# A change to a kernel

A Trainium2 kernel in Tile for eight cores. Each change is traced through the code before it is run; then its result is given, and at the end why.

## The inputs

From the reference program:

~~~python
D_MODEL = 1024
BATCH = 1
SEQ = 256
DEPTH = 1
MEM_LEN = 256
MOBA_HEADS = 8
MOBA_HEAD_DIM = 64
MOBA_BLOCK = 256
MOBA_TOPK = 3
MOBA_Q_CHUNK = 32
RET_HEADS = 4
RET_QK_DIM = 128
RET_V_DIM = 128
RET_CHUNK = 128
ROPE_BASE = 10000.0
MEM_HEADS = 4
MEM_HEAD_DIM = 128
REL_BUCKETS = 32
REL_MAX_DIST = 2048
D_FF = 2816
CONV_WIDTH = 3
EPS = 1e-6
NEG_INF = -1e30
MOBA_W = MOBA_HEADS * MOBA_HEAD_DIM
RET_QK_W = RET_HEADS * RET_QK_DIM
RET_V_W = RET_HEADS * RET_V_DIM
MEM_W = MEM_HEADS * MEM_HEAD_DIM
IN_SIZES = (MOBA_W, MOBA_W, MOBA_W, RET_QK_W, RET_QK_W, RET_V_W, RET_V_W, MEM_W, D_MODEL, D_MODEL, D_MODEL)
IN_SPLIT_AT = tuple(int(s) for s in np.cumsum(IN_SIZES)[:-1])
D_IN = int(sum(IN_SIZES))
kernel_name = "hybrid_moba_retention_memory_block"
_drawn_inputs = setup_float32
def setup_float32(seed: int = 0) -> dict:
    key = jax.random.key(0)
    ks = jax.random.split(key, 18)
    f32 = jnp.float32
    L = DEPTH
    def dense(k, shape, fan_in):
        return jax.random.normal(k, shape, f32) * fan_in ** -0.5
    def gain(k, shape):
        return 1.0 + 0.02 * jax.random.normal(k, shape, f32)
    return {
        "x": jax.random.normal(ks[0], (BATCH, SEQ, D_MODEL), f32),
        "mem": jax.random.normal(ks[1], (BATCH, MEM_LEN, D_MODEL), f32),
        "g_mix": gain(ks[2], (L, D_MODEL)),
        "w_in": dense(ks[3], (L, D_MODEL, D_IN), D_MODEL),
        "rel_bias": 0.5 * jax.random.normal(ks[4], (REL_BUCKETS, MOBA_HEADS), f32),
        "ret_gn_gain": gain(ks[5], (L, RET_V_W)),
        "g_mem": gain(ks[6], (L, D_MODEL)),
        "w_mem_kv": dense(ks[7], (L, D_MODEL, 2 * MEM_W), D_MODEL),
        "w_br_attn": dense(ks[8], (L, MOBA_W, D_MODEL), MOBA_W),
        "w_br_ret": dense(ks[9], (L, RET_V_W, D_MODEL), RET_V_W),
        "w_br_mem": dense(ks[10], (L, MEM_W, D_MODEL), MEM_W),
        "w_out": dense(ks[11], (L, D_MODEL, D_MODEL), D_MODEL),
        "g_ffn": gain(ks[12], (L, D_MODEL)),
        "w_up": dense(ks[13], (L, D_MODEL, 2 * D_FF), D_MODEL),
        "conv_w": dense(ks[14], (L, CONV_WIDTH, 2 * D_FF), CONV_WIDTH),
        "conv_b": 0.02 * jax.random.normal(ks[15], (L, 2 * D_FF), f32),
        "w_down": dense(ks[16], (L, D_FF, D_MODEL), D_FF),
        "g_final": gain(ks[17], (D_MODEL,)),
    }
def setup_float32(seed=0):
    import zlib
    import numpy as np
    out = dict(_drawn_inputs(seed))
    spreads = {}
    factors = {'g_mix': 3.677,
     'ret_gn_gain': 7.899,
     'g_mem': 8.0,
     'g_ffn': 13.132,
     'conv_b': 12.597,
     'g_final': 8.229,
     'rel_bias': 2.822}
    for name, (base, spread) in spreads.items():
        noise = np.random.default_rng([zlib.crc32(name.encode()), seed]).standard_normal(out[name].shape)
        drawn = base * np.exp(spread * noise) if base else spread * noise
        out[name] = jnp.asarray(drawn.astype(out[name].dtype))
    for name, factor in factors.items():
        out[name] = (out[name] * factor).astype(out[name].dtype)
    return out
def setup_inputs():
    return {k: jnp.asarray(v).astype(jnp.bfloat16) for k, v in setup_float32(0).items()}
~~~

## The kernel

This version passes the check below. Parts that the changes do not touch are left out, as marked.

~~~python
import math
import numpy as np
import ml_dtypes
import concourse.bass as bass
from concourse import mybir
from concourse.libnrt import PhysicalAddress, get_dma_mask_from_physical, logical_to_physical_core_id
BF = mybir.dt.bfloat16
F32 = mybir.dt.float32
F32R = mybir.dt.float32r
U16 = mybir.dt.uint16
AF = mybir.ActivationFunctionType
OP = mybir.AluOpType
AX = mybir.AxisListType
EPS = 1e-6
GROUP = [list(range(8))]
def input_shard_spec():
    r8 = ("core_a", "core_b", "hbm")
    pair8 = ("core_b", "hbm", "core_a")
    return {
        "rel_bias": (None, r8),
        "w_br_attn": (None, None, pair8),
        "w_br_ret": (None, None, pair8),
        "w_br_mem": (None, None, pair8),
        "w_out": (None, None, r8),
        "g_ffn": (None, r8),
        "w_down": (None, None, r8),
        "g_final": (r8,),
    }
def _bf(a):
    return np.ascontiguousarray(np.asarray(a, np.float32).astype(ml_dtypes.bfloat16))
# ... lines 31 to 56 left out
def kernel(tc, ins, outs):
# ... lines 58 to 63 left out
    SYNC = mybir.DependencyInfo(mybir.DependencyClass.Sync, mybir.DependencyReason.DATA)
    def after(one, first):
        tc.add_manual_dep(one.ins, first.ins.name, SYNC)
    w_in = ins["w_in"][0]
    w_kv = ins["w_mem_kv"][0]
    from contextlib import ExitStack
    with ExitStack() as st:
        st.enter_context(tc.manual_schedule())
        cp = st.enter_context(tc.sbuf_pool(name="cp", bufs=1))
        wk = st.enter_context(tc.sbuf_pool(name="wk", bufs=2))
        pst = st.enter_context(tc.psum_pool(name="pst", bufs=2))
        psm = st.enter_context(tc.psum_pool(name="psm", bufs=5))
        psz = st.enter_context(tc.psum_pool(name="psz", bufs=1))
        def T(shape, dt, name, pool=cp):
            return pool.tile(shape, dt, name=name)
        def PT(name):
            return pst.tile([128, 1024], BF, name=name, tag="tp")
        def PM(name):
            return psm.tile([128, 512], F32, name=name, tag="mm")
        HALF = [slice(0, 128), slice(128, 256)]
# ... lines 84 to 89 left out
        gm = T([128, 2, 8], BF, "gm")
        nc.sync.dma_start(out=x_sb[0][:], in_=ins["x"][0, 0:128, :])
        nc.scalar.dma_start(out=x_sb[1][:], in_=ins["x"][0, 128:256, :])
        warm = T([128, 512], BF, "warm")
        nc.vector.memset(warm[:], 0.0)
# ... lines 95 to 97 left out
        nc.scalar.activation(hot[:], warm[:, 0:1], AF.Exp)
        nc.gpsimd.dma_start(out=relx[0:32, :], in_=ins["rel_bias"][:, :])
        nc.gpsimd.dma_start(out=oneh[:], in_=onehot_d[:])
        nc.gpsimd.dma_start(out=gm[:, 0, :], in_=ins["g_mix"][0].rearrange("(p k) -> p k", k=8))
        for half, step, base in ((ident, -1, 0), (flip, 1, -127)):
            nc.gpsimd.affine_select(
                out=half, in_=half, compare_op=OP.not_equal, fill=1.0, base=base, pattern=[[step, 128]], channel_multiplier=1
            )
        def keep_warm(n):
            wps = PM("wps")
            while n > 0:
                w = min(n, 4) * 128
                nc.tensor.matmul(wps[:, 0:w], lhsT=warm[:, 0:128], rhs=warm[:, 0:w], start=True, stop=True)
                n -= 4
        pid = nc.partition_id()
        keep_warm(14)
        is_ret = pid < 4
        role = pid // 4
        head = pid % 4
        def wload(dst, src, cond=None):
            kw = {} if cond is None else dict(cond=cond)
            return nc.sync.dma_start(out=dst, in_=src, **kw)
        def pk(w):
            return w.rearrange("(p k) c -> p k c", k=8)
        wa = T([128, 8, 3, 64], BF, "wa")
        for s in range(2):
            wload(wa[:, :, s, :], pk(w_in[:, bass.ds(pid * 64 + 512 * s, 64)]))
        m_sb = [T([128, 1024], BF, f"m{m}") for m in range(2)]
        for m in range(2):
            wload(m_sb[m][:], ins["mem"][0, HALF[m], :], role)
        wload(gm[:, 1, :], ins["g_mem"][0].rearrange("(p k) -> p k", k=8), role)
        wq = T([128, 8, 128], BF, "wq")
        wload(wq[:], pk(w_in[:, bass.ds(pid * 128 + role * 1536 + 1536, 128)]))
        rot = T([128, 512], BF, "rot")
        wload(rot[0:64, :], rot_d[:], is_ret)
        wkr = T([128, 8, 128], BF, "wkr")
        wvr = T([128, 8, 128], BF, "wvr")
        wgr = T([128, 8, 128], BF, "wgr")
        wkm = T([128, 8, 128], BF, "wkm")
        wvm = T([128, 8, 128], BF, "wvm")
        dec = T([128, 256], BF, "dec")
        wload(wkr[:], pk(w_in[:, bass.ds(head * 128 + 2048, 128)]), is_ret)
        km_load = wload(wkm[:], pk(w_kv[:, bass.ds(head * 128, 128)]), role)
        wload(wvr[:], pk(w_in[:, bass.ds(head * 128 + 2560, 128)]), is_ret)
        wload(wvm[:], pk(w_kv[:, bass.ds(head * 128 + 512, 128)]), role)
        wload(dec[:], dec_d[bass.ds(head, 1), :, :].rearrange("o p f -> (o p) f"), is_ret)
        wload(wgr[:], pk(w_in[:, bass.ds(head * 128 + 3072, 128)]), is_ret)
        wload(wa[:, :, 2, :], pk(w_in[:, bass.ds(pid * 64 + 1024, 64)]))
        wz = T([128, 4, 3, 256], BF, "wz")
        for b in range(3):
            wload(wz[:, :, b, :], pk(w_in[:, bass.ds(head * 256 + 4096 + 1024 * b, 256)])[:, bass.ds(role * 4, 4), :])
        wba = T([128, 4, 128], BF, "wba")
        wload(wba[:], ins["w_br_attn"][0].rearrange("(p h) c -> p h c", h=4))
        wbr = T([128, 8, 128], BF, "wbr")
        wload(wbr[0:64, :, :], ins["w_br_ret"][0].rearrange("(p h) c -> p h c", h=8))
        wload(wbr[64:128, :, :], ins["w_br_mem"][0].rearrange("(p h) c -> p h c", h=8))
        wu = T([128, 8, 704], BF, "wu")
        def uload(s, k0, n):
            dst, col, w = (slice(0, 352), 0, 352) if s == 0 else (slice(384, 704), 2816, 320)
            return wload(
                wu[:, k0 : k0 + n, dst],
                ins["w_up"][0][k0 * 128 : (k0 + n) * 128, bass.ds(pid * 352 + col, w)].rearrange("(k p) c -> p k c", p=128),
            )
        def uload_rest():
            return wload(wu[:, :, 352:384], ins["w_up"][0][:, bass.ds(pid * 352 + 2816 + 320, 32)].rearrange("(k p) c -> p k c", p=128))
        ya_all = [T([128, 4, 128], BF, f"ya_all{m}") for m in range(2)]
        yr_all = [T([128, 8, 128], BF, f"yr_all{m}") for m in range(2)]
        mg_all = [T([128, 8, 128], BF, f"mg_all{m}") for m in range(2)]
        h_all = T([128, 2, 8, 128], BF, "h_all")
        ss_all = [T([128, 128], BF, f"ss_all{m}") for m in range(2)]
        a_all = [[T([128, n, 128], BF, f"a_all{m}{i}") for i, n in enumerate((8, 8, 6))] for m in range(2)]
        f_all = [T([128, 8, 132], U16, f"f_all{m}") for m in range(2)]
        z_got = [T([128, 256], BF, f"z_got{b}") for b in range(3)]
        cc = st.enter_context(
            tc.collective(
                replica_groups=GROUP,
                shared_outs=[t[:] for t in (*ya_all, *yr_all, *mg_all, h_all, *(t[0:32, :] for t in ss_all), *a_all[0], *a_all[1], *f_all, *z_got)],
                sems=21,
            )
        )
        sems = list(cc.sems)
        def send(dst, src, pat, **sizes):
            s = sems.pop(0)
            inc = cc.remote_dma_broadcast_einops(dst, src, remote_sem=s, repeat=pat, sizes=sizes or None)
            return (s, inc, dst), cc.last_trigger
        def recv(h):
            cc.wait_inc(h[0], h[1], acquire=[h[2]])
        for t in ss_all:
            nc.vector.memset(t[32:64, :], 0.0)
            nc.vector.memset(t[64:128, :], 0.0)
# ... lines 188 to 201 left out
        ident32 = T([128, 128], F32, "ident32")
        nc.gpsimd.tensor_copy(ident32[:], ident)
        def rsqrt_cols(dst, src):
            nc.gpsimd.tensor_scalar(dst, src, EPS, None, OP.add)
            nc.gpsimd.tensor_tensor(dst, dst, mhalf[:, 0 : src.shape[1]], OP.pow)
        def row_diag(col, nm):
            dg = T([128, 128], F32R, nm)
            nc.vector.tensor_scalar(dg[:], ident32[:], col, None, OP.mult)
            return dg
        def square(src, m, ss):
            junk = wk.tile([128, 1024], BF, name="junk")
            nc.scalar.activation(junk[:], src[m][:], AF.Square, scale=1.0 / 32.0, accum_out=ss[:, m : m + 1])
        def transpose_tiles():
            return [PT("tp"), PT("tp")] + [psm.tile([128, 1024], BF, name="tq", tag="mm") for _ in range(2)]
        def transposed(tps, src, m):
            for q in range(4):
                for k2 in range(2):
                    nc.tensor.transpose(
                        tps[q][:, k2 * 256 + m * 128 : k2 * 256 + m * 128 + 128],
                        src[m][:].rearrange("t (p k) -> t k p", k=8)[:, q * 2 + k2, :],
                        ident,
                    )
        def gained(dstT, tps, gi, k, on_act=False):
            src = tps[k // 2][:, (k % 2) * 256 : (k % 2) * 256 + 256]
            if on_act:
                nc.scalar.activation(dstT[:, k, :], src, AF.Copy, scale=gm32[:, gi, k : k + 1])
            else:
                nc.vector.tensor_scalar(dstT[:, k, :], src, gm32[:, gi, k : k + 1], None, OP.mult)
        def row_scale(rps, dg, rbc):
            for m in range(2):
                nc.tensor.matmul(rps[:, HALF[m]], lhsT=onesq[:], rhs=dg[m][:], start=True, stop=True)
            nc.scalar.activation(rbc[:], rps[:, 0:256], AF.Copy)
        def proj_T(ps, w, xt):
            for k in range(8):
                nc.tensor.matmul(ps, lhsT=w(k), rhs=xt[:, k, :], start=(k == 0), stop=(k == 7))
        def proj_N(ps, w, xt, m):
            for k in range(8):
                nc.tensor.matmul(ps, lhsT=xt[:, k, HALF[m]], rhs=w(k), start=(k == 0), stop=(k == 7))
# ... lines 240 to 245 left out
        transposed(xtp, x_sb, 0)
        bps = PM("bps")
        nc.tensor.matmul(bps[0:1, 0:384], lhsT=relx[:], rhs=oneh[:], start=True, stop=True)
        brow = T([1, 384], BF, "brow")
        brow_done = nc.scalar.activation(brow[:], bps[0:1, 0:384], AF.Copy)
        transposed(xtp, x_sb, 1)
        rsqrt_cols(xrs[:], xss[:])
        toep = T([128, 256], BF, "toep")
        b0 = brow[:]
        nc.gpsimd.dma_start(out=toep[:], in_=bass.AP(tensor=b0.tensor, offset=b0.offset, ap=[list(b0.ap[0]), [1, 128], [1, 256]]))
        after(km_load, brow_done)
        for k in (4, 0, 1, 2, 3):
            gained(xT, xtp, 0, k)
        for k in (6, 7, 5):
            gained(xT, xtp, 0, k, True)
        keep_warm(8)
        xdg = [row_diag(xrs[:, m : m + 1], f"xdg{m}") for m in range(2)]
        xbc = T([128, 256], F32, "xbc")
        qT = T([64, 256], BF, "qT")
        kT = T([64, 256], BF, "kT")
        def moba_qk_proj(split=True):
            qk = PM("qk")
            for j, k in enumerate((4, 6, 0, 7, 1, 2, 5, 3)):
                nc.tensor.matmul(qk[:, 0:256], lhsT=wa[:, k, 0:2, :], rhs=xT[:, k, :], start=(j == 0), stop=(j == 7))
                if split and j == 5:
                    row_scale(PM("xrp"), xdg, xbc)
            return qk
        def moba_qk_evac(qk):
            nc.vector.scalar_tensor_tensor(qT[:], qk[0:64, 0:256], 0.125, xbc[0:64, :], OP.mult, OP.mult)
            nc.vector.tensor_tensor(kT[:], qk[64:128, 0:256], xbc[64:128, :], OP.mult)
        va = T([128, 2, 64], BF, "va")
        pn = T([128, 384], BF, "pn")
        pT = T([128, 384], BF, "pT")
        yaT = T([64, 256], BF, "yaT")
        yT = [T([128, 128], BF, f"yT{m}") for m in range(2)]
        qT2 = T([128, 512], BF, "qT2")
        vr = T([128, 2, 128], BF, "vr")
        tz = T([128, 3, 256], BF, "tz")
        gn = T([128, 1], BF, "gn")
        cw = T([9, 352], BF, "cw")
        def small_loads():
            nc.gpsimd.dma_start(out=cw[8:9, 0:128], in_=ins["g_ffn"][0].rearrange("(o c) -> o c", o=1))
            cwv = ins["conv_w"][0].rearrange("r (s c) -> s r c", s=2)
            for s in range(2):
                nc.gpsimd.dma_start(out=cw[s * 3 : s * 3 + 3, :], in_=cwv[s, :, bass.ds(pid * 352, 352)])
            nc.gpsimd.dma_start(out=cw[6:8, :], in_=ins["conv_b"].rearrange("o (s c) -> (o s) c", s=2)[:, bass.ds(pid * 352, 352)])
        def moba_v():
            vps = PM("vps")
            for m in range(2):
                proj_N(vps[:, m * 64 : m * 64 + 64], lambda k: wa[:, k, 2, :], xT, m)
            return vps
        def moba_vcopy(vps):
            for m in range(2):
                nc.scalar.activation(va[:, m, :], vps[:, m * 64 : m * 64 + 64], AF.Copy, scale=xrs[:, m : m + 1])
        def moba_s(m):
            s = PM("s")
            n = 128 * (m + 1)
            nc.tensor.matmul(s[:, 0:n], lhsT=qT[:, HALF[m]], rhs=kT[:, 0:n], start=True, stop=False)
            nc.tensor.matmul(s[:, 0:128], lhsT=toep[:, HALF[m]], rhs=flip, start=False, stop=(m == 0))
            if m == 1:
                nc.tensor.matmul(s[:, 128:256], lhsT=toep[:, 0:128], rhs=flip, start=False, stop=True)
            return s
        def softmax_a(ps, n, scale, nm):
            mx = T([128, 1], F32, nm + "mx")
            nc.vector.reduce_max(mx[:], ps, axis=AX.X, negate=True)
            if scale is not None:
                nc.vector.tensor_scalar(mx[:], mx[:], scale, None, OP.mult)
            sm = T([128, 1], F32, nm + "sm")
            p = T([128, n], BF, nm + "p")
            nc.scalar.activation(p[:], ps, AF.Exp, bias=mx[:], scale=1.0 if scale is None else scale, accum_out=sm[:])
            return p, sm
        def softmax_b(p, sm, dst):
            nc.vector.reciprocal(sm[:], sm[:])
            nc.vector.tensor_scalar(dst, p[:], sm[:], None, OP.mult)
        def moba_pT(fill=None):
            tpa = PT("tpa")
            for b in range(3):
                nc.tensor.transpose(tpa[:, b * 128 : b * 128 + 128], pn[:, b * 128 : b * 128 + 128], ident)
                if b == 0 and fill is not None:
                    fill()
            nc.scalar.activation(pT[:], tpa[:, 0:384], AF.Copy)
        def moba_y():
            yps = PM("yps")
            nc.tensor.matmul(yps[0:64, 0:256], lhsT=va[:, 0, :], rhs=pT[:, 0:256], start=True, stop=False)
            nc.tensor.matmul(yps[0:64, 128:256], lhsT=va[:, 1, :], rhs=pT[:, 256:384], start=False, stop=True)
            nc.scalar.activation(yaT[:], yps[0:64, 0:256], AF.Copy)
        zown = [psz.tile([128, 512], F32, name="zown0", tag="zz")]
        z_put = [T([128, 256], BF, f"z_put{b}") for b in range(3)]
        wzo = T([128, 3, 4, 128], BF, "wzo")
        xo = T([128, 4, 128], BF, "xo")
        def z_pair(zp, b, side):
            c = slice(128 - side * 128, 256 - side * 128)
            for k in range(4):
                nc.tensor.matmul(zp, lhsT=wz[:, k, b, c], rhs=xT[:, side * 4 + k, :], start=(k == 0), stop=(k == 3))
        def z_mine(side, b):
            c = slice(side * 128, side * 128 + 128)
            for k in range(4):
                nc.tensor.matmul(
                    zown[0][:, b * 128 : b * 128 + 128], lhsT=wz[:, k, b, c], rhs=xT[:, side * 4 + k, 0:128], start=(b == 0 and k == 0), stop=False
                )
        def z_keep(side):
            nc.gpsimd.tensor_copy(xo[:], xT[:, side * 4 : side * 4 + 4, 128:256])
            for b in range(3):
                nc.gpsimd.tensor_copy(wzo[:, b], wz[:, :, b, side * 128 : side * 128 + 128])
        def z_late():
            zown.append(PM("zown1"))
            for b in range(3):
                for k in range(4):
                    nc.tensor.matmul(zown[1][:, b * 128 : b * 128 + 128], lhsT=wzo[:, b, k, :], rhs=xo[:, k, :], start=(b == 0 and k == 0), stop=False)
        def z_join(m):
            for b in range(3):
                nc.tensor.matmul(zown[m][:, b * 128 : b * 128 + 128], lhsT=ident, rhs=z_got[b][:, HALF[m]], start=False, stop=(b == 2))
        def z_gate(m):
            zs = wk.tile([128, 3, 128], F32, name="zs")
            nc.vector.tensor_tensor(
                zs[:],
                zown[m][:, 0:384].rearrange("p (b f) -> p b f", b=3),
                xbc[:, HALF[m]].rearrange("p (o f) -> p o f", o=1).to_broadcast([128, 3, 128]),
                OP.mult,
            )
            nc.scalar.activation(tz[:, :, HALF[m]], zs[:], AF.Tanh, scale=0.5)
        guard = tc.If(is_ret)
        with guard as arm:
            xh = T([128, 2], F32, "xh")
            nc.gpsimd.tensor_scalar(xh[:], xrs[:], 0.5, None, OP.mult)
            x2 = T([128, 2], F32, "x2")
            nc.gpsimd.tensor_tensor(x2[:], xrs[:], xrs[:], OP.mult)
            xe = T([128, 2], F32, "xe")
            nc.gpsimd.tensor_scalar(xe[:], xss[:], EPS, EPS, OP.add, OP.mult)
            nc.gpsimd.dma_start(out=gn[:], in_=ins["ret_gn_gain"][0][bass.ds(head * 128, 128)].rearrange("(p o) -> p o", o=1))
            moba_qk_evac(moba_qk_proj())
            nc.scalar.activation(rot[64:128, 0:256], rot[0:64, 0:256], AF.Copy)
            nc.scalar.activation(rot[64:128, 256:512], rot[0:64, 256:512], AF.Copy, scale=-1.0)
            t1 = T([128, 512], F32, "t1")
            t2 = T([128, 512], F32, "t2")
            def rotary_a(ps, e):
                c = slice(e * 256, e * 256 + 256)
                p = ps[:, 0:256]
                nc.vector.tensor_tensor(t1[:, c], p, rot[:, 0:256], OP.mult)
                nc.vector.tensor_tensor(t2[0:64, c], p[64:128, :], rot[64:128, 256:512], OP.mult)
                nc.vector.tensor_tensor(t2[64:128, c], p[0:64, :], rot[0:64, 256:512], OP.mult)
            def rotary_b(e, eng):
                c = slice(e * 256, e * 256 + 256)
                eng.tensor_tensor(qT2[:, c], t1[:, c], t2[:, c], OP.add)
            rq = PM("rq")
            proj_T(rq[:, 0:256], lambda k: wq[:, k, :], xT)
            rotary_a(rq, 0)
            rotary_b(0, nc.gpsimd)
            small_loads()
            rk = PM("rk")
            proj_T(rk[:, 0:256], lambda k: wkr[:, k, :], xT)
            s0 = moba_s(0)
            s1 = moba_s(1)
            rotary_a(rk, 1)
            e0 = softmax_a(s0[:, 0:128], 128, None, "sa0")
            rotary_b(1, nc.vector)
            vps2 = PM("rv")
            for m in range(2):
                proj_N(vps2[:, HALF[m]], lambda k: wvr[:, k, :], xT, m)
            for m in range(2):
                nc.scalar.activation(vr[:, m, :], vps2[:, HALF[m]], AF.Copy, scale=x2[:, m : m + 1])
            e1 = softmax_a(s1[:, 0:256], 256, None, "sa1")
            gps = [PM(f"rg{m}") for m in range(2)]
            sp = PM("rs")
            nc.tensor.matmul(sp[:, 0:256], lhsT=qT2[:, 256:384], rhs=qT2[:, 0:256], start=True, stop=True)
            nc.tensor.matmul(sp[:, 256:384], lhsT=qT2[:, 384:512], rhs=qT2[:, 128:256], start=True, stop=True)
            sd = T([128, 384], BF, "sd")
            nc.vector.tensor_tensor(sd[:, 0:256], sp[:, 0:256], dec[:], OP.mult)
            nc.vector.tensor_tensor(sd[:, 256:384], sp[:, 256:384], dec[:, 0:128], OP.mult)
            proj_N(gps[0][:, 0:128], lambda k: wgr[:, k, :], xT, 0)
            yp = PM("ryp")
            nc.tensor.matmul(yp[:, 0:128], lhsT=sd[:, 0:128], rhs=vr[:, 0, :], start=True, stop=True)
            nc.tensor.matmul(yp[:, 128:256], lhsT=sd[:, 128:256], rhs=vr[:, 0, :], start=True, stop=False)
            nc.tensor.matmul(yp[:, 128:256], lhsT=sd[:, 256:384], rhs=vr[:, 1, :], start=False, stop=True)
            proj_N(gps[1][:, 0:128], lambda k: wgr[:, k, :], xT, 1)
            vps = moba_v()
            pp = pst.tile([128, 512], F32, name="pp", tag="tp")
            z_pair(pp[:, 0:256], 0, 0)
            tg = T([128, 256], F32, "tg")
            gg = T([128, 256], F32, "gg")
            mv = T([128, 2, 2], F32, "mv")
            bst = [T([128, 6], F32, f"bst{m}") for m in range(2)]
            for m in range(2):
                nc.vector.bn_stats(bst[m][:], yp[:, HALF[m]])
            for m in range(2):
                nc.vector.bn_aggr(mv[:, m, :], bst[m][:])
            softmax_b(*e0, pn[:, 0:128])
            softmax_b(*e1, pn[:, 128:384])
            rsd = T([128, 2], F32, "rsd")
            nc.gpsimd.tensor_tensor(rsd[:], mv[:, :, 1], xe[:], OP.add)
            nc.gpsimd.tensor_tensor(rsd[:], rsd[:], mhalf[:], OP.pow)
            gn32 = T([128, 1], F32, "gn32")
            nc.gpsimd.tensor_scalar(gn32[:], gn[:], 0.5, None, OP.mult)
            for m in range(2):
                nc.scalar.activation(tg[:, HALF[m]], gps[m][:, 0:128], AF.Tanh, scale=xh[:, m : m + 1])
            moba_vcopy(vps)
            z_keep(0)
            nc.scalar.activation(z_put[0][:], pp[:, 0:256], AF.Copy)
            moba_pT()
            z_pair(pp[:, 256:512], 1, 0)
            nc.scalar.activation(z_put[1][:], pp[:, 256:512], AF.Copy)
            pp2 = PM("pp2")
            moba_y()
            z_pair(pp2[:, 0:256], 2, 0)
            nc.scalar.activation(z_put[2][:], pp2[:, 0:256], AF.Copy)
            for m in range(2):
                nc.vector.scalar_tensor_tensor(gg[:, HALF[m]], tg[:, HALF[m]], 1.0, gps[m][:, 0:128], OP.add, OP.mult)
            yc = T([128, 256], F32, "yc")
            for m in range(2):
                nc.vector.tensor_scalar(yc[:, HALF[m]], yp[:, HALF[m]], mv[:, m, 0:1], rsd[:, m : m + 1], OP.subtract, OP.mult)
            tpr = [PT(f"tpr{m}") for m in range(2)]
            for m in range(2):
                yg = T([128, 128], BF, f"yg{m}")
                nc.vector.scalar_tensor_tensor(yg[:], gg[:, HALF[m]], xrs[:, m : m + 1], yc[:, HALF[m]], OP.mult, OP.mult)
                nc.tensor.transpose(tpr[m][:, 0:128], yg[:], ident)
                if m == 0:
                    z_mine(0, 0)
# ... lines 463 to 466 left out
        with arm.Else():
            mss = T([128, 2], F32, "mss")
            mrs = T([128, 2], F32, "mrs")
            mT = T([128, 8, 256], BF, "mT")
            square(m_sb, 0, mss)
            mtp = transpose_tiles()
            qk = moba_qk_proj(False)
            transposed(mtp, m_sb, 0)
            row_scale(PM("xrp"), xdg, xbc)
            transposed(mtp, m_sb, 1)
            nc.vector.tensor_copy(gm32[:, 1, :], gm[:, 1, :])
            junkm = T([128, 1024], BF, "junkm")
            nc.vector.scalar_tensor_tensor(junkm[:], m_sb[1][:], 1.0 / 1024.0, m_sb[1][:], OP.mult, OP.mult, accum_out=mss[:, 1:2])
            rsqrt_cols(mrs[:], mss[:])
            small_loads()
            for k in range(4):
                gained(mT, mtp, 1, k)
            for k in range(4, 8):
                gained(mT, mtp, 1, k, True)
            mdg = [row_diag(mrs[:, m : m + 1], f"mdg{m}") for m in range(2)]
            mbc = T([128, 256], F32, "mbc")
            rq = PM("rq")
            proj_T(rq[:, 0:256], lambda k: wq[:, k, :], xT)
            rk = PM("rk")
            for j, k in enumerate((4, 0, 5, 1, 6, 2, 7, 3)):
                nc.tensor.matmul(rk[:, 0:256], lhsT=wkm[:, k, :], rhs=mT[:, k, :], start=(j == 0), stop=(j == 7))
            mrp = pst.tile([128, 512], F32, name="mrp", tag="tp")
            for m in range(2):
                nc.tensor.matmul(mrp[:, HALF[m]], lhsT=onesq[:], rhs=mdg[m][:], start=True, stop=True)
            nc.scalar.activation(mbc[:], rk[:, 0:256], AF.Copy)
            nc.vector.scalar_tensor_tensor(qT2[:, 0:256], rq[:, 0:256], 128 ** -0.5, xbc[:], OP.mult, OP.mult)
            moba_qk_evac(qk)
            s0 = moba_s(0)
            s1 = moba_s(1)
            nc.vector.tensor_tensor(qT2[:, 256:512], mbc[:], mrp[:, 0:256], OP.mult)
            sps = [PM(f"ms{m}") for m in range(2)]
            pm = T([128, 2, 256], BF, "pm")
            for m in range(2):
                nc.tensor.matmul(sps[m][:, 0:256], lhsT=qT2[:, HALF[m]], rhs=qT2[:, 256:512], start=True, stop=True)
            e0 = softmax_a(s0[:, 0:128], 128, None, "sa0")
            e1 = softmax_a(s1[:, 0:256], 256, None, "sa1")
            es = [softmax_a(sps[m][:, 0:256], 256, None, f"sm{m}") for m in range(2)]
            vps2 = PM("mv")
            for m in range(2):
                proj_N(vps2[:, HALF[m]], lambda k: wvm[:, k, :], mT, m)
            softmax_b(*e0, pn[:, 0:128])
            softmax_b(*e1, pn[:, 128:384])
            vps = moba_v()
            moba_vcopy(vps)
            pp = pst.tile([128, 512], F32, name="pp", tag="tp")
            z_pair(pp[:, 0:256], 0, 1)
            nc.scalar.activation(z_put[0][:], pp[:, 0:256], AF.Copy)
            moba_pT()
            z_keep(1)
            pp2 = PM("pp2")
            z_pair(pp2[:, 0:256], 1, 1)
            for m in range(2):
                nc.scalar.activation(vr[:, m, :], vps2[:, HALF[m]], AF.Copy, scale=mrs[:, m : m + 1])
            for m in range(2):
                softmax_b(*es[m], pm[:, m, :])
            tpm = PT("tpm")
            for m in range(2):
                for kt in range(2):
                    nc.tensor.transpose(tpm[:, kt * 256 + m * 128 : kt * 256 + m * 128 + 128], pm[:, m, kt * 128 : kt * 128 + 128], ident)
            pmT = T([128, 512], BF, "pmT")
            nc.vector.tensor_copy(pmT[:], tpm[:, 0:512])
            nc.vector.tensor_copy(z_put[1][:], pp2[:, 0:256])
            moba_y()
            z_pair(pp2[:, 256:512], 2, 1)
            nc.scalar.activation(z_put[2][:], pp2[:, 256:512], AF.Copy)
            yp = PM("myp")
            for kt in range(2):
                nc.tensor.matmul(yp[:, 0:256], lhsT=vr[:, kt, :], rhs=pmT[:, kt * 256 : kt * 256 + 256], start=(kt == 0), stop=(kt == 1))
            for m in range(2):
                nc.vector.tensor_copy(yT[m][:], yp[:, HALF[m]])
            for b in range(3):
                z_mine(1, b)
        ya_h, yr_h = [], []
        z_sems = [sems.pop(0) for _ in range(3)]
        z_inc = [0]
        def z_swap(bs):
            for arm in tc.SwitchCoreId([mybir.EngineType.Pool], n=256):
                base = arm.logical - arm.logical % 8
                me, you = (logical_to_physical_core_id(base + r, arm.node_id_4, trn_type="TRN2") for r in (arm.logical % 8, arm.logical % 8 ^ 4))
                to = PhysicalAddress.from_phys(you)
                mask = get_dma_mask_from_physical(me, you)
                z_inc[0] = bin(mask).count("1")
                for b in bs:
                    cc.remote_dma(z_got[b][:], z_put[b][:], remote_sem=z_sems[b], pid=to.pnc, routing_id=to.rid, dma_engine_mask=mask)
        def z_recv():
            for b in range(3):
                cc.wait_inc(z_sems[b], z_inc[0], acquire=[z_got[b][:]])
        def ya_send(m):
            ya_h.append(send(ya_all[m][:], yaT[:, HALF[m]], "R (a h) f -> S (R a) h f", a=16, h=4)[0])
        def yr_send(m):
            yr_h.append(send(yr_all[m][:], yT[m][:], "R (a h) f -> S (R a) h f", a=16, h=8)[0])
        z_swap((0, 1))
        ya_send(0)
        z_swap((2,))
        yr_send(0)
        ya_send(1)
        yr_send(1)
        ident2 = T([128, 128], BF, "ident2")
        heads_done = nc.gpsimd.tensor_scalar(ident2[:], ident, 2.0, None, OP.mult)
        wo = T([128, 8, 128], BF, "wo")
        wov = ins["w_out"][0].rearrange("(q e a h) c -> e q a (h c)", e=2, a=16, h=8)
        for e in range(2):
            for q in range(4):
                wo_load = wload(wo[e * 64 + q * 16 : e * 64 + q * 16 + 16, :, :].rearrange("a h c -> a (h c)"), wov[e, q])
                if e == 0 and q == 0:
                    after(wo_load, heads_done)
        uload(0, 0, 2)
        mg_h = []
        pas = [pst.tile([128, 512], F32, name=f"pa{m}", tag="tp") for m in range(2)]
        pbs = {}
        ma = T([128, 256], BF, "ma")
        mps = [T([128, 2, 128], BF, f"mp{m}") for m in range(2)]
        mgs = [T([128, 128], BF, f"mg{m}") for m in range(2)]
        def attn(m):
            recv(ya_h[m])
            for h in range(4):
                nc.tensor.matmul(pas[m][:, 0:128], lhsT=wba[:, h, :], rhs=ya_all[m][:, h, :], start=(h == 0), stop=(h == 3))
        def attn_gate(m):
            nc.vector.scalar_tensor_tensor(ma[:, HALF[m]], tz[:, 0, HALF[m]], 1.0, pas[m][:, 0:128], OP.add, OP.mult)
        def branches(m):
            recv(yr_h[m])
            for b in range(2):
                pbs[m, b] = PM(f"pb{m}{b}")
            for h in range(8):
                for b in range(2):
                    rows = slice(b * 64, b * 64 + 64)
                    nc.tensor.matmul(pbs[m, b][:, 0:128], lhsT=wbr[rows, h, :], rhs=yr_all[m][rows, h, :], start=(h == 0), stop=(h == 7))
        def gated(m, b):
            nc.vector.scalar_tensor_tensor(mps[m][:, b, :], tz[:, 1 + b, HALF[m]], 1.0, pbs[m, b][:, 0:128], OP.add, OP.mult)
        def add_ma(m):
            nc.vector.tensor_tensor(mps[m][:, 0, :], mps[m][:, 0, :], ma[:, HALF[m]], OP.add)
        def merged(m):
            return nc.vector.tensor_tensor(mgs[m][:], mps[m][:, 0, :], mps[m][:, 1, :], OP.add)
        def merge_send(m):
            hnd, _ = send(mg_all[m][:], mgs[m][:], "R (a h) f -> S (R a) h f", a=16, h=8)
            mg_h.append(hnd)
# ... lines 608 to 621 left out
        merge_send(0)
        after(uload(0, 2, 2), d0)
        z_gate(1)
        attn_gate(1)
# ... lines 626 to 629 left out
        merge_send(1)
        after(uload(0, 4, 3), d1)
        nc.scalar.activation(hot[:], epsc[:], AF.Abs_reciprocal_sqrt)
        cps = PT("cps")
        cws = T([128, 3, 8], F32, "cws")
        for i in range(3):
            n, r = (128, 9) if i == 0 else (128, 8) if i == 1 else (96, 8)
            nc.tensor.transpose(cps[0:n, i * 16 : i * 16 + r], cw[0:r, i * 128 : i * 128 + n], ident[0:r, 0:r])
        nc.vector.tensor_copy(cws[:, 0:2, :], cps[:, 0:32].rearrange("p (i e) -> p i e", i=2)[:, :, 0:8])
        nc.vector.tensor_copy(cws[0:96, 2, :], cps[0:96, 32:40])
# ... lines 640 to 642 left out
        def make_diag(i, s, act=(2,)):
            n = 128 if i < 2 else 96
            for t in range(3):
                d = T([n, n], BF, f"dg{i}{s}{t}")
                if t in act:
                    nc.scalar.activation(d[:], ident[0:n, 0:n], AF.Copy, scale=cws[0:n, i, s * 3 + t : s * 3 + t + 1])
                else:
                    nc.vector.tensor_scalar(d[:], ident[0:n, 0:n], cws[0:n, i, s * 3 + t : s * 3 + t + 1], None, OP.mult)
                diag[i, s, t] = d
# ... lines 652 to 661 left out
        def h_mm(m):
            hp = PM("hp")
            nc.tensor.matmul(hp[:, 0:128], lhsT=x_sb[m][:, bass.ds(pid * 128, 128)], rhs=ident2[:], start=True, stop=False)
            for h in range(8):
                nc.tensor.matmul(hp[:, 0:128], lhsT=wo[:, h, :], rhs=mg_all[m][:, h, :], start=False, stop=(h == 7))
            hps.append(hp)
        def h_squares(m):
            hsq = T([128, 128], BF, f"hsq{m}")
            done = nc.scalar.activation(hsq[:], hps[m][:, 0:128], AF.Square, scale=0.5 / 32.0)
            nc.scalar.activation(hT[:, HALF[m]], hps[m][:, 0:128], AF.Copy, scale=0.5)
            hsqs.append(hsq)
            return done
        def h_gain(m):
            hg = T([128, 128], BF, f"hg{m}")
            hg_done = nc.vector.tensor_scalar(hg[:], hps[m][:, 0:128], gf32[:], None, OP.mult)
            hnd, _ = send(h_all[:, m], hg[:], "R p f -> S p R f")
            h_h.append(hnd)
            return hg_done
        def ss_part(m):
            ssp = hps[m][:, 128:256]
            nc.tensor.matmul(ssp, lhsT=onesb[:], rhs=hsqs[m][:], start=True, stop=True)
            ssr = T([4, 128], BF, f"ssr{m}")
            done = nc.vector.tensor_scalar(ssr[:], ssp[0:4, :], 1.0 / 4.0, None, OP.mult)
            hnd, _ = send(ss_all[m][0:32, :], ssr[:], "R p f -> S (R p) f")
            ss_h.append(hnd)
            return done
        wdv = ins["w_down"][0].rearrange("(r j) c -> r j c", j=352)
        def wd_big(eng, r):
            return eng.dma_start(
                out=wd[r * 16 : r * 16 + 16, 0:16, :].rearrange("a (i h) c -> a i (h c)", i=2),
                in_=wdv[r, 0:256, :].rearrange("(i a h) c -> a i (h c)", i=2, h=8),
            )
        def wd_small(eng, r):
            return eng.dma_start(out=wd[r * 16 : r * 16 + 16, 16:22, :], in_=wdv[r, 256:352, :].rearrange("(a h) c -> a h c", h=6))
# ... lines 696 to 698 left out
        h_squares(0)
        after(uload(0, 7, 1), hg0)
        uload_rest()
        uload(1, 0, 1)
# ... lines 703 to 707 left out
        hsq1 = h_squares(1)
        after(uload(1, 1, 3), hsq1)
        uload(1, 4, 2)
        uload(1, 6, 2)
# ... lines 712 to 715 left out
        def ffn_rstd(m):
            recv(ss_h[m])
            sst = pst.tile([128, 512], F32, name="sst", tag="tp")
            nc.tensor.matmul(sst[:, 0:128], lhsT=onesb[:], rhs=ss_all[m][:], start=True, stop=True)
            nc.scalar.activation(rstd[:, HALF[m]], sst[:, 0:128], AF.Abs_reciprocal_sqrt, bias=epsc[:])
        def ffn_up(m, i, s, between=None, lo=0, hi=8):
            if lo == 0:
                ups[m, i, s] = psz.tile([128, 512], F32, name="up", tag="zz") if m == 1 and (i, s) in ((2, 0), (1, 1)) else PM("up")
            c = s * 384 + i * 128
            for k in range(lo, hi):
                nc.tensor.matmul(ups[m, i, s][:, 0:128], lhsT=wu[:, k, c : c + 128], rhs=h_all[:, m, k, :], start=(k == 0), stop=(k == 7))
                if k == 4 and between is not None:
                    between()
        def ffn_up_pair():
            for m in range(2):
                ups[m, 2, 1] = PM("up")
            for k in range(8):
                for m in range(2):
                    nc.tensor.matmul(ups[m, 2, 1][m * 64 : m * 64 + 64, 0:128], lhsT=wu[:, k, 640:704], rhs=h_all[:, m, k, :], start=(k == 0), stop=(k == 7))
        def ffn_u_pair(m):
            r = slice(m * 64, m * 64 + 64)
            nc.vector.tensor_tensor(ub[1][2][0:64, m * 128 + 2 : m * 128 + 130], ups[m, 2, 1][r, 0:128], rstd[r, HALF[m]], OP.mult)
        def ffn_u_rest(m):
            r = slice(96, 128)
            nc.vector.tensor_tensor(ub[1][2][64:96, m * 128 + 2 : m * 128 + 130], ups[m, 2, 0][r, 0:128], rstd[r, HALF[m]], OP.mult)
        def ffn_u(m, i, s):
            n = 128 if i < 2 else 96
            nc.vector.tensor_tensor(ub[s][i][0:n, m * 128 + 2 : m * 128 + 130], ups[m, i, s][0:n, 0:128], rstd[0:n, HALF[m]], OP.mult)
        def ffn_conv(m, i, s):
            n = 128 if i < 2 else 96
            u = ub[s][i]
            lo = m * 128
            cv = ups[m, i, s][0:n, 128:256]
            for t in range(3):
                nc.tensor.matmul(cv, lhsT=diag[i, s, t][:], rhs=u[0:n, lo + t : lo + t + 128], start=(t == 0), stop=(t == 2))
            return cv
        ges, taps = {}, {}
        def ffn_gelu(m, i, cg):
            n = 128 if i < 2 else 96
            ge = T([n, 128], F32, f"ge{m}{i}")
            nc.scalar.activation(ge[:], cg, AF.Gelu, bias=cws[0:n, i, 6:7])
            ges[m, i] = ge
        def tap_first(m, i, s):
            n = 128 if i < 2 else 96
            tp0 = T([n, 128], F32, f"tap{m}{i}{s}")
            nc.scalar.activation(tp0[:], ub[s][i][0:n, m * 128 : m * 128 + 128], AF.Copy, scale=cws[0:n, i, s * 3 : s * 3 + 1])
            taps[m, i, s] = tp0
        def tap_add(m, i, s, t):
            n = 128 if i < 2 else 96
            c = taps[m, i, s]
            nc.vector.scalar_tensor_tensor(
                c[:], ub[s][i][0:n, m * 128 + t : m * 128 + t + 128], cws[0:n, i, s * 3 + t : s * 3 + t + 1], c[:], OP.mult, OP.add
            )
        def tap_rest(m, i, s):
            for t in (1, 2):
                tap_add(m, i, s, t)
            return taps[m, i, s][:]
        def ffn_send(m, i, cu):
            n = 128 if i < 2 else 96
            ac = T([n, 128], BF, f"ac{m}{i}")
            nc.vector.scalar_tensor_tensor(ac[:], cu, cws[0:n, i, 7:8], ges[m, i][:], OP.add, OP.mult)
            hnd, _ = send(a_all[m][i][:], ac[:], "R (a h) f -> S (R a) h f", a=16, h=n // 16)
            a_h[m, i] = hnd
        dps = [None, None]
        def down_start(m):
            dps[m] = pst.tile([128, 512], F32, name="dp", tag="tp")
            nc.tensor.matmul(dps[m][:, 0:128], lhsT=hT[:, HALF[m]], rhs=ident, start=True, stop=False)
        def down(m, i, last=False, between={}):
            recv(a_h[m, i])
            n = (8, 8, 6)[i]
            for h in range(n):
                nc.tensor.matmul(dps[m][:, 0:128], lhsT=a_all[m][i][:, h, :], rhs=wd[:, i * 8 + h, :], start=False, stop=(last and h == n - 1))
                if h in between:
                    between[h]()
# ... lines 790 to 859 left out
        for m in range(2):
# ... lines 861 to 865 left out
            junk2 = wk.tile([128, 128], F32, name="junk2")
# ... lines 867 to 880 left out
        with tc.If(pid == 0):
            for m in range(2):
                cc.wait_inc(f_sems[m], f_inc, acquire=[f_all[m][:]])
                ssf = T([128, 1], F32, f"ssf{m}")
                junk3 = T([128, 8], F32, f"junk3{m}")
# ... lines 886 to 892 left out
~~~

## The check

Each version is built for the chip and then run in the instruction-level simulator with its race detector on. The run must end, and the outputs must be finite and agree with the reference within bounds. A version can fail by a data race, a semaphore race, a deadlock, NaN or inf, wrong values, a read of memory that it has not written, or a refusal by the build. The simulator fills memory that was never written with NaN and refuses most reads of bytes that still belong to an earlier tile. Tile gives a tile its slot at its first write; tiles of one tag take their slots in the order in which the code first writes them, while other ready work may be reordered; a deadlock over slots is found when the kernel is built.

## Change 1, to the kernel above

~~~diff
--- before.py
+++ after.py
@@ -146,6 +146,14 @@
         wz = T([128, 4, 3, 256], BF, "wz")
         for b in range(3):
             wload(wz[:, :, b, :], pk(w_in[:, bass.ds(head * 256 + 4096 + 1024 * b, 256)])[:, bass.ds(role * 4, 4), :])
+        gn = T([128, 1], BF, "gn")
+        cw = T([9, 352], BF, "cw")
+        wload(gn[:], ins["ret_gn_gain"][0][bass.ds(head * 128, 128)].rearrange("(p o) -> p o", o=1), is_ret)
+        wload(cw[8:9, 0:128], ins["g_ffn"][0].rearrange("(o c) -> o c", o=1))
+        cwv = ins["conv_w"][0].rearrange("r (s c) -> s r c", s=2)
+        for t in range(2):
+            wload(cw[t * 3 : t * 3 + 3, :], cwv[t, :, bass.ds(pid * 352, 352)])
+        wload(cw[6:8, :], ins["conv_b"].rearrange("o (s c) -> (o s) c", s=2)[:, bass.ds(pid * 352, 352)])
         wba = T([128, 4, 128], BF, "wba")
         wload(wba[:], ins["w_br_attn"][0].rearrange("(p h) c -> p h c", h=4))
         wbr = T([128, 8, 128], BF, "wbr")
@@ -172,7 +180,7 @@
             tc.collective(
                 replica_groups=GROUP,
                 shared_outs=[t[:] for t in (*ya_all, *yr_all, *mg_all, h_all, *(t[0:32, :] for t in ss_all), *a_all[0], *a_all[1], *f_all, *z_got)],
-                sems=21,
+                sems=22,
             )
         )
         sems = list(cc.sems)
@@ -281,14 +289,6 @@
         qT2 = T([128, 512], BF, "qT2")
         vr = T([128, 2, 128], BF, "vr")
         tz = T([128, 3, 256], BF, "tz")
-        gn = T([128, 1], BF, "gn")
-        cw = T([9, 352], BF, "cw")
-        def small_loads():
-            nc.gpsimd.dma_start(out=cw[8:9, 0:128], in_=ins["g_ffn"][0].rearrange("(o c) -> o c", o=1))
-            cwv = ins["conv_w"][0].rearrange("r (s c) -> s r c", s=2)
-            for s in range(2):
-                nc.gpsimd.dma_start(out=cw[s * 3 : s * 3 + 3, :], in_=cwv[s, :, bass.ds(pid * 352, 352)])
-            nc.gpsimd.dma_start(out=cw[6:8, :], in_=ins["conv_b"].rearrange("o (s c) -> (o s) c", s=2)[:, bass.ds(pid * 352, 352)])
         def moba_v():
             vps = PM("vps")
             for m in range(2):
@@ -372,7 +372,6 @@
             nc.gpsimd.tensor_tensor(x2[:], xrs[:], xrs[:], OP.mult)
             xe = T([128, 2], F32, "xe")
             nc.gpsimd.tensor_scalar(xe[:], xss[:], EPS, EPS, OP.add, OP.mult)
-            nc.gpsimd.dma_start(out=gn[:], in_=ins["ret_gn_gain"][0][bass.ds(head * 128, 128)].rearrange("(p o) -> p o", o=1))
             moba_qk_evac(moba_qk_proj())
             nc.scalar.activation(rot[64:128, 0:256], rot[0:64, 0:256], AF.Copy)
             nc.scalar.activation(rot[64:128, 256:512], rot[0:64, 256:512], AF.Copy, scale=-1.0)
@@ -391,7 +390,6 @@
             proj_T(rq[:, 0:256], lambda k: wq[:, k, :], xT)
             rotary_a(rq, 0)
             rotary_b(0, nc.gpsimd)
-            small_loads()
             rk = PM("rk")
             proj_T(rk[:, 0:256], lambda k: wkr[:, k, :], xT)
             s0 = moba_s(0)
@@ -419,8 +417,8 @@
             nc.tensor.matmul(yp[:, 128:256], lhsT=sd[:, 256:384], rhs=vr[:, 1, :], start=False, stop=True)
             proj_N(gps[1][:, 0:128], lambda k: wgr[:, k, :], xT, 1)
             vps = moba_v()
-            pp = pst.tile([128, 512], F32, name="pp", tag="tp")
-            z_pair(pp[:, 0:256], 0, 0)
+            pp = [pst.tile([128, 512], F32, name="pp", tag="tp")]
+            z_pair(pp[0][:, 0:256], 0, 0)
             tg = T([128, 256], F32, "tg")
             gg = T([128, 256], F32, "gg")
             mv = T([128, 2, 2], F32, "mv")
@@ -440,14 +438,14 @@
                 nc.scalar.activation(tg[:, HALF[m]], gps[m][:, 0:128], AF.Tanh, scale=xh[:, m : m + 1])
             moba_vcopy(vps)
             z_keep(0)
-            nc.scalar.activation(z_put[0][:], pp[:, 0:256], AF.Copy)
+            nc.scalar.activation(z_put[0][:], pp[0][:, 0:256], AF.Copy)
             moba_pT()
-            z_pair(pp[:, 256:512], 1, 0)
-            nc.scalar.activation(z_put[1][:], pp[:, 256:512], AF.Copy)
-            pp2 = PM("pp2")
+            pp += [PM("pp1"), PM("pp2")]
+            z_pair(pp[1][:, 0:256], 1, 0)
+            nc.scalar.activation(z_put[1][:], pp[1][:, 0:256], AF.Copy)
             moba_y()
-            z_pair(pp2[:, 0:256], 2, 0)
-            nc.scalar.activation(z_put[2][:], pp2[:, 0:256], AF.Copy)
+            z_pair(pp[2][:, 0:256], 2, 0)
+            nc.scalar.activation(z_put[2][:], pp[2][:, 0:256], AF.Copy)
             for m in range(2):
                 nc.vector.scalar_tensor_tensor(gg[:, HALF[m]], tg[:, HALF[m]], 1.0, gps[m][:, 0:128], OP.add, OP.mult)
             yc = T([128, 256], F32, "yc")
@@ -478,7 +476,6 @@
             junkm = T([128, 1024], BF, "junkm")
             nc.vector.scalar_tensor_tensor(junkm[:], m_sb[1][:], 1.0 / 1024.0, m_sb[1][:], OP.mult, OP.mult, accum_out=mss[:, 1:2])
             rsqrt_cols(mrs[:], mss[:])
-            small_loads()
             for k in range(4):
                 gained(mT, mtp, 1, k)
             for k in range(4, 8):
@@ -518,8 +515,8 @@
             nc.scalar.activation(z_put[0][:], pp[:, 0:256], AF.Copy)
             moba_pT()
             z_keep(1)
-            pp2 = PM("pp2")
-            z_pair(pp2[:, 0:256], 1, 1)
+            pp2 = [PM("pp1"), PM("pp2")]
+            z_pair(pp2[0][:, 0:256], 1, 1)
             for m in range(2):
                 nc.scalar.activation(vr[:, m, :], vps2[:, HALF[m]], AF.Copy, scale=mrs[:, m : m + 1])
             for m in range(2):
@@ -529,11 +526,11 @@
                 for kt in range(2):
                     nc.tensor.transpose(tpm[:, kt * 256 + m * 128 : kt * 256 + m * 128 + 128], pm[:, m, kt * 128 : kt * 128 + 128], ident)
             pmT = T([128, 512], BF, "pmT")
+            nc.vector.tensor_copy(z_put[1][:], pp2[0][:, 0:256])
             nc.vector.tensor_copy(pmT[:], tpm[:, 0:512])
-            nc.vector.tensor_copy(z_put[1][:], pp2[:, 0:256])
             moba_y()
-            z_pair(pp2[:, 256:512], 2, 1)
-            nc.scalar.activation(z_put[2][:], pp2[:, 256:512], AF.Copy)
+            z_pair(pp2[1][:, 0:256], 2, 1)
+            nc.scalar.activation(z_put[2][:], pp2[1][:, 0:256], AF.Copy)
             yp = PM("myp")
             for kt in range(2):
                 nc.tensor.matmul(yp[:, 0:256], lhsT=vr[:, kt, :], rhs=pmT[:, kt * 256 : kt * 256 + 256], start=(kt == 0), stop=(kt == 1))
@@ -543,6 +540,7 @@
                 z_mine(1, b)
         ya_h, yr_h = [], []
         z_sems = [sems.pop(0) for _ in range(3)]
+        z_done = sems.pop(0)
         z_inc = [0]
         def z_swap(bs):
             for arm in tc.SwitchCoreId([mybir.EngineType.Pool], n=256):
@@ -552,7 +550,8 @@
                 mask = get_dma_mask_from_physical(me, you)
                 z_inc[0] = bin(mask).count("1")
                 for b in bs:
-                    cc.remote_dma(z_got[b][:], z_put[b][:], remote_sem=z_sems[b], pid=to.pnc, routing_id=to.rid, dma_engine_mask=mask)
+                    cc.remote_dma(z_got[b][:], z_put[b][:], remote_sem=z_sems[b], local_sem=z_done, pid=to.pnc, routing_id=to.rid, dma_engine_mask=mask)
+                    cc.wait_inc(z_done, z_inc[0] - (b == 2), acquire_for_writing=[z_put[b][:]])
         def z_recv():
             for b in range(3):
                 cc.wait_inc(z_sems[b], z_inc[0], acquire=[z_got[b][:]])
@@ -566,15 +565,15 @@
         yr_send(0)
         ya_send(1)
         yr_send(1)
+        cc.wait_inc(z_done, 1, acquire_for_writing=[t[:] for t in z_put], block_collective=True)
         ident2 = T([128, 128], BF, "ident2")
         heads_done = nc.gpsimd.tensor_scalar(ident2[:], ident, 2.0, None, OP.mult)
         wo = T([128, 8, 128], BF, "wo")
         wov = ins["w_out"][0].rearrange("(q e a h) c -> e q a (h c)", e=2, a=16, h=8)
         for e in range(2):
-            for q in range(4):
-                wo_load = wload(wo[e * 64 + q * 16 : e * 64 + q * 16 + 16, :, :].rearrange("a h c -> a (h c)"), wov[e, q])
-                if e == 0 and q == 0:
-                    after(wo_load, heads_done)
+            wo_load = wload(wo[e * 64 : e * 64 + 64, :, :].rearrange("p h c -> p (h c)"), wov[e])
+            if e == 0:
+                after(wo_load, heads_done)
         uload(0, 0, 2)
         mg_h = []
         pas = [pst.tile([128, 512], F32, name=f"pa{m}", tag="tp") for m in range(2)]
~~~

### Trace

1. The hunks in order.
 - Loads: `gn` and `cw` are allocated after `wz` and loaded by five `wload` calls on the sync queue. `gn` has `cond=is_ret`.
 - Collective: `sems=21` becomes 22.
 - The `gn`/`cw` allocations, `small_loads()` and its two calls, and the gpsimd load of `gn` are removed.
 - Retention arm: `pp` is a list of one "tp" tile and two "mm" tiles, where one "tp" tile held two products.
 - Memory arm: `pp2` becomes two "mm" tiles, and the copy into `z_put[1]` moves before `pmT`.
 - `z_done` is popped. `z_swap` gets `local_sem=z_done` and a wait after each DMA, and one wait of 1 follows `yr_send(1)`.
 - `wo` is loaded by two DMAs of 64 partitions, not eight of 16.

2. `cw` first. Rows 0..2 come from t=0, rows 3..5 from t=1 through `cwv[t, :, bass.ds(pid * 352, 352)]`, shape [3, 352] on both sides. Rows 6..7 come from `conv_b` as [2, 352]. Row 8 gets 128 columns of `g_ffn`. The readers are `cw[0:r, i * 128 : i * 128 + n]` with r=9 only for i=0 (columns 0..127), else r=8 and at most column 351. Every byte read is written, with the same sources as before. The name `t` in that loop is rebound by later loops and read by no deferred function.

3. Is `gn` read on a core that skipped its load? The load is conditional on `is_ret`; the only printed reader is `gn32` in the arm `tc.If(is_ret)`. Cores 4 to 7 take the other arm. The load's source uses `head`, defined above it as `pid % 4`. The later `gn` allocation is removed, so no second tile shadows the loaded one.

4. Can the sync queue cycle? The new loads stand behind `km_load`, which `after(km_load, brow_done)` holds until the ACT copy of `brow`. That copy needs `relx`, `oneh` and the matmul into `bps`; the loads of the first two are on gpsimd. Nothing before `brow_done` reads `gn` or `cw`. `wvr`, `wz` and others already sat behind the same edge. No cycle arises.

5. "mm" slots in the retention arm, five in all. When `pp[1]` is first written, `gps[0]`, `gps[1]` and `yp` are live; `rs` was last read by `sd`, and `vps` by `moba_vcopy`, both earlier in the code. `pp[1]` is the fourth live tile and `yps` the fifth. `pp[2]` is first written after `yps` although its `PM` call is earlier; a slot goes with the first write. By then `pp[1]` has had its last read into `z_put[1]` and `yps` its copy into `yaT`, both on ACT and neither waiting for `pp[2]`. Slots suffice without the later `gg` or `yc`.

6. "tp", two slots: `pp[0]`, `tpa`, `tpr0`, `tpr1`. `pp[0]` now ends at the copy into `z_put[0]`, before `moba_pT`, and `tpa` ends inside it. The pressure falls. Each list entry holds 128 x 512 F32, one 2 KiB bank, so a group with its own `start` clears no open group of another tile.

7. Memory arm. At the first write of `pp2[0]`, `mv` is still live, as is whichever of `vps` and the `ms` banks is still being read; the score banks were last read by the exponentials earlier in code. `vr` reads `mv` next. Then come `yps`, `pp2[1]` and `myp`. `pp2[0]` ends at the DVE copy into `z_put[1]`, which precedes `moba_y`. Does the moved copy block DVE? It needs only the four matmuls of `z_pair`, issued before the `tpm` transposes; `pmT` needs the transposes, which follow `softmax_b`, earlier on DVE. No cycle, and all three `z_put` are filled.

8. Semaphore count. ya 2, yr 2, mg 2, h 2, ss 2, a 6 and the 3 of z make 19; `f_sems[m]` gives 2 more, 21, the old constant. `z_done` makes 22. The pop of `z_done` comes after the three `z_sems` and before the sends, the same order on every core.

9. `z_done` values. Let n be `z_inc[0]`, the popcount of the mask. The waits take n for b=0, n for b=1, n-1 for b=2, then 1: total 3n, against three DMAs that post n each if every selected engine posts one. Is an increment left over or missing? The sums agree, if the wait takes off what it names.

10. Can different increments meet a wait? The Trainium skill's DMA page warns that two DMAs in flight sharing one semaphore can meet a wait early. Here DMA 1 is issued only after the full n of DMA 0 on the same Pool stream, and DMA 2 after the full n of DMA 1, so one transfer's increments are outstanding at a time. The n-1 wait for b=2 is partial: any n-1 of n engines meet it, and an intermediate value shows nothing of which bytes landed. But no code printed rewrites `z_put`, and the remaining 1 is awaited afterwards with the three tiles named. The data consumers on the peer wait on `z_sems[b]` at full n. Whether the detector objects to the partial count is behaviour of the collective layer that no line settles.

11. Does the Pool wait deadlock? A core waits on `z_done`, the `local_sem` of its own DMAs, not on their arrival in the peer's `z_got`, which has no earlier writer or reader on the peer. The peer does the same symmetrically; neither completion needs the peer's later sends. `yaT` and `yT` sends are delayed only.

12. `wo`. `wov[e]` is [4, 16, 1024], the destination [64, 1024]. Order of elements: q outer, a inner, so partition e*64 + q*16 + a, as the four separate loads gave. The q step is 2*16*8 rows and the a step 8 rows, so the two source dims cannot merge. Is the rank mismatch refused? The passing `toep` load already pairs an out of [128, 256] with a hand-built source of three dims, [1, 128, 256], so ranks need not be equal, though that one differs by a size-1 dim. Elements: 64 x 1024 on both sides. `after(wo_load, heads_done)` still binds e=0.

13. Weighing. Data, slots and counts close. The residue is the partial `z_done` wait (C) and the unequal shapes of `wo` (H). The riskiest new access is DMA b=2 with its split wait, closed by `cc.wait_inc(z_done, 1, ...)` and the peer's full `z_sems` wait. The forecast is that the version passes, with moderate confidence.

Verdict before the run: it passes the check (chance of passing: 66 in 100).

### Result

The version passed the check.

## Why change 1 passed

A near version read memory that it had not written, or went out of bounds:

~~~text
concourse.bass_interp.WorkerFailure: Worker process crashed during simulation: 1 (exit code 1), 2 (exit code 1), 3 (exit code 1), 5 (exit code 1), 6 (exit code 1), 7 (exit code 1)
Worker 1 raised ValueError: wo_2280: access pattern [[16384, 4], [1, 16384]] at element offset 0, with 2-byte elements, spans bytes [0, 32768) of each partition, counted from the tensor's first byte there, but the tensor's bytes there are [0, 2048). On trn2 a run past the end does not wrap into the next partition: it lands on whatever is allocated after the tensor in the same one. Keep the access inside the tensor, or allocate one tensor that covers the whole range
[cut]
~~~

From that version to this one:

~~~diff
--- before.py
+++ after.py
@@ -572,5 +572,5 @@
         wov = ins["w_out"][0].rearrange("(q e a h) c -> e q a (h c)", e=2, a=16, h=8)
         for e in range(2):
-            wo_load = wload(wo[e * 64 : e * 64 + 64, :, :].rearrange("(q a) h c -> q a (h c)", q=4), wov[e])
+            wo_load = wload(wo[e * 64 : e * 64 + 64, :, :].rearrange("p h c -> p (h c)"), wov[e])
             if e == 0:
                 after(wo_load, heads_done)
~~~

The easiest place to break is the merged `wo` load: one DMA now covers 64 partitions where four covered 16 each. The line that keeps it right is `wo[e * 64 : e * 64 + 64, :, :].rearrange("p h c -> p (h c)")`. Its leading dim is the partition, stepping one row of 8 x 128 = 1024 elements, with 1024 elements inside the row. The splitting into q and a stays on the DRAM side, in `wov[e]`.

The near version split the partitions on the SBUF side with `"(q a) h c -> q a (h c)", q=4`. The message shows the result: `[[16384, 4], [1, 16384]]`. The step 16384 is 16 rows, and the run of 16384 elements spans 32768 bytes where the tensor has 2048. The message says that a run past the end does not wrap into the next partition. The DMA page of the Trainium skill gives the rule behind it: an SBUF-side pattern takes its partition from dim 0 only, and later steps run on inside that row.

The other new risk, `z_done`, holds because the per-DMA `cc.wait_inc` calls only declare counts. They add up to n + n + (n - 1) = 3n - 1, and the blocking wait adds 1. That wait is met only at 3n, when all three transfers have posted everything; no printed line rewrites `z_put`.

On a chip. No chip run of this version is shown, and a pass in the simulator leaves that open.

The trace in hindsight. No step decided it well: step 12 has the right sizes, but tests rank mismatch and omits that on the SBUF side dim 0 alone may step partitions.

Step 10 is false in "DMA 1 is issued only after the full n of DMA 0" and "any n-1 of n engines meet it": those `cc.wait_inc` calls execute nothing, so all three transfers may be in flight, and the blocking wait is met at 3n. Step 11 is false in "`yaT` and `yT` sends are delayed only": the blocking wait comes after `yr_send(1)`, so it holds later sends such as `merge_send`.

The pass settles the doubts on the partial count and on unequal `wo` shapes for the simulator. Step 8's pair for `f_sems` and step 9's posting per engine rest partly on unprinted lines.

To carry over. When several SBUF DMAs over partition slices are merged into one, check that the SBUF-side pattern's dim 0 alone steps partitions, with the later steps inside the row, and do the splitting on the DRAM side.
